# A change to a kernel

A Trainium2 kernel in Tile. Each change is traced through the code before it is run; then its result is given, and at the end why.

## The inputs

From the reference program:

~~~python
D_MODEL = 1024
BATCH = 1
SEQ = 128
DEPTH = 2
DEC_BATCH = 1
DEC_SEQ = 512
PAST_LEN = 256
GRID_W = 64
N_MIXERS = 2
N_HYENA_LAYERS = (DEPTH + 1) // 2
N_ATTN_LAYERS = DEPTH // 2
N_HEADS = 8
N_KV_HEADS = 2
HEAD_DIM = 128
QKV_DIM = (N_HEADS + 2 * N_KV_HEADS) * HEAD_DIM
Q_BLOCK = 128
ROPE_THETA = 10000.0
QK_EPS = 1e-6
HYENA_ORDER = 2
POS_EMB_DIM = 33
FILTER_WIDTH = 64
N_INNER_MLPS = 2
FAST_DECAY_PCT = 0.3
SLOW_DECAY_PCT = 1.5
DECAY_TARGET = 1e-2
MOD_SHIFT = 0.0
D_FF = 2816
LN_EPS = 1e-5
N_MOD = 6
DN_ALPHA = (2 * DEPTH) ** 0.25
DN_BETA = (8 * DEPTH) ** -0.25
kernel_name = 'hybrid_hyena_gqa_diffusion_step'
F32 = jnp.float32
~~~

The reference program's inputs, by name, type and shape:

~~~text
x_prompt: float32 [1, 128, 1024]
x_sample: float32 [1, 512, 1024]
cache_k: float32 [1, 1, 256, 2, 128]
cache_v: float32 [1, 1, 256, 2, 128]
c: float32 [1, 1024]
c_ctx: float32 [1024]
w_mod: float32 [2, 1024, 6144]
b_mod: float32 [2, 6144]
ln_g: float32 [2, 2, 1024]
ln_b: float32 [2, 2, 1024]
hy_in_w: float32 [1, 1024, 3072]
hy_in_b: float32 [1, 3072]
hy_short_w: float32 [1, 3, 3072]
hy_short_b: float32 [1, 3072]
hy_pos_w1: float32 [1, 33, 64]
hy_pos_b1: float32 [1, 64]
hy_pos_w2: float32 [1, 2, 64, 64]
hy_pos_b2: float32 [1, 2, 64]
hy_pos_wout: float32 [1, 64, 2048]
hy_freq: float32 [1, 64]
hy_filt_bias: float32 [1, 1024]
hy_out_w: float32 [1, 1024, 1024]
hy_out_b: float32 [1, 1024]
at_qkv_w: float32 [1, 1024, 1536]
at_qkv_b: float32 [1, 1536]
at_q_gain: float32 [1, 128]
at_k_gain: float32 [1, 128]
at_o_w: float32 [1, 1024, 1024]
at_o_b: float32 [1, 1024]
ff_in_w: float32 [2, 1024, 5632]
ff_in_b: float32 [2, 5632]
ff_conv_w: float32 [2, 3, 5632]
ff_conv_b: float32 [2, 5632]
ff_out_w: float32 [2, 2816, 1024]
ff_out_b: float32 [2, 1024]
~~~

## The kernel

This version passes the check below. Parts that the changes do not touch are left out, as marked.

~~~python
import math
from contextlib import ExitStack
import numpy as np
import concourse.bacc as bacc
import concourse.bass as bass
import concourse.tile as tile
from concourse import bass_utils, mybir
from concourse.masks import make_identity
F32 = mybir.dt.float32
F32R = mybir.dt.float32r
I32 = mybir.dt.int32
AF = mybir.ActivationFunctionType
ALU = mybir.AluOpType
AX = mybir.AxisListType
P = 128
D = 1024
KD = D // P
L = 512
LC = 128
NT = L + LC
FF = 2816
KF = FF // P
WC = 644
WO = 642
C0 = 514
ALPHA = 4.0 ** 0.25
SCALE = 128.0 ** -0.5
# ... lines 28 to 33 stand in the diff
def shape_constants():
    f4 = np.float32
    def pos(n):
        t = np.linspace(0.0, 1.0, n, dtype=f4)[:, None]
        w = (f4(2.0 * math.pi) * np.arange(n, dtype=f4) / f4(n)).astype(f4)
        f = np.linspace(1e-4, 15, 16, dtype=f4)
        ang = (w[:, None] * f[None, :]).astype(f4).astype(np.float64)
        z = np.concatenate([t, np.cos(ang), -np.sin(ang)], -1).astype(f4)
        lo, hi = math.log(1e-2) / 1.5, math.log(1e-2) / 0.3
        deltas = np.abs(np.linspace(lo, hi, D, dtype=f4))
# ... lines 44 to 49 left out
    zpos = np.zeros((P, NT // 2), f4)
    zpos[0:33] = z[:, 0:NT // 2]
    zpos[64:97] = z[:, NT // 2:]
    decay = np.concatenate([dl[perm], dc], 0).reshape(5, P, 4, 256).transpose(1, 2, 0, 3)
# ... lines 54 to 56 left out
    flt = np.stack([np.cos(np.outer(d[0::2], w)), np.cos(np.outer(d[1::2], w)),
# ... lines 58 to 65 left out
    s1 = np.sin(np.outer(np.arange(LC), wc))
    cdft = np.stack([c1, s1, c1.T / LC, -s1.T / LC]).transpose(1, 0, 2).astype(f4)
    rows = np.repeat(np.arange(L // 64), 64).astype(f4)
# ... lines 69 to 78 left out
def laid_out(x):
    def col(a):
        return a.reshape(-1, P).T
    def dup(a):
        return np.concatenate([a, a]).reshape(P, 1)
    parts = [("c", col(x["c"])), ("cc", col(x["c_ctx"])), ("bm0", col(x["b_mod"][0])), ("bm1", col(x["b_mod"][1])),
             ("hv", np.concatenate([col(x["hy_in_b"]), col(x["hy_short_w"]), col(x["hy_short_b"])], 1)),
             ("ln_g", col(x["ln_g"])), ("ln_b", col(x["ln_b"])),
             ("hob", col(x["hy_out_b"])), ("aob", col(x["at_o_b"])), ("fob", col(x["ff_out_b"]))]
    parts += [("fb0", dup(x["hy_pos_b1"][0])), ("fb1", dup(x["hy_pos_b2"][0, 0])), ("fb2", dup(x["hy_pos_b2"][0, 1])),
              ("freq", dup(x["hy_freq"][0]))]
    n = 0
    for k, a in parts:
        COLS[k] = (n, n + a.shape[1])
        n += a.shape[1]
    out = {"cols": np.concatenate([a for _, a in parts], 1)}
# ... lines 95 to 98 left out
        fm[64 * r:64 * r + 64, 1, 64 * r:64 * r + 64] = w2[0]
        fm[64 * r:64 * r + 64, 2 + r, :] = np.concatenate([w2[1], w2[1]], 1)
    out["fmat"] = fm
    wo = x["hy_pos_wout"][0].reshape(64, 2, 4, 256).transpose(0, 2, 1, 3)
    out["wout"] = np.concatenate([wo, wo], 0)
    out["fv"] = np.stack([np.concatenate([col(x["ff_in_b"][l]), col(x["ff_conv_w"][l]), col(x["ff_conv_b"][l])], 1)
                          for l in range(2)])
    out["filt_bias"] = x["hy_filt_bias"]
    xt = np.concatenate([x["x_sample"][0], x["x_prompt"][0]], 0)
    out["xt"] = xt.T.reshape(KD, P, NT).transpose(1, 0, 2)
# ... lines 109 to 115 stand in the diff
    out["qkv"] = x["at_qkv_w"][0].reshape(KD, P, 3, 512).transpose(2, 1, 0, 3)
    out["qkv_b"] = x["at_qkv_b"]
    g = [x["at_k_gain"][0], x["at_q_gain"][0]]
    out["gains"] = np.stack([np.concatenate(g), np.concatenate([a.reshape(64, 2)[:, ::-1].reshape(P) for a in g])])
    out["ck"] = x["cache_k"][0, 0].transpose(2, 1, 0)
    out["cv"] = x["cache_v"][0, 0].reshape(2, P, 256).transpose(1, 0, 2)
    out["ln_g"] = x["ln_g"][1, 1].reshape(1, D)
    out["ln_b"] = x["ln_b"][1, 1].reshape(1, D)
    return out
class TokenPass:
    def __init__(self, b, act, kt, w, nn, toks, lo_eng, before=None, tail=0):
        self.b, self.act, self.kt, self.w, self.nn, self.toks, self.lo_eng = b, act, kt, w, nn, toks, lo_eng
        self.rk, self.wk = 4 // nn, 2 // nn
        self.parts, self.raws, self.ws = {}, {}, {}
        self.before, self.tail = before, tail
        self.order = list(range(kt))
        if before:
            first = (kt - 1) // self.wk * self.wk - 2 * self.wk
            self.order = self.order[first:] + self.order[:first]
        self.next = 0
    def weights(self, k):
        b, g = self.b, k // self.wk
        if g not in self.ws:
            r = k // self.rk
            if r not in self.raws:
                m = min(self.rk, self.kt - r * self.rk)
                raw = b.raw([P, m, self.nn * 512])
# ... lines 143 to 149 left out
    def prep(self, j):
        while self.next <= min(j, self.kt - 1):
            if self.next == 0 and self.before:
                last = max(self.before.ws)
                self.ws = {g: self.before.ws[g] for g in range(last - 2, last + 1)}
            k = self.order[self.next]
            n = 2 if self.before and self.tail and k % 2 == 0 and k + 1 in self.order[self.next + 1:self.next + 2] else 1
            for i in range(n):
                self.parts[k + i] = [self.weights(k + i)]
            for i, p in enumerate(self.act(k, n, self.toks)):
                self.parts[k + i].append(p)
            self.next += n
    def run(self, done, hooks, follow=None):
        b, kt, nn = self.b, self.kt, self.nn
        ahead = 2 if self.tail else 1
        outs = {(i, n): b.ps1() for i in self.toks for n in range(nn)}
        def product(j, i):
            k = self.order[j]
            (wh, wl), parts = self.parts[k]
            ah, al = parts[i]
            for n in range(nn):
                cs = slice(n * 512, (n + 1) * 512)
                b.mm3(outs[i, n], ah, al, wh[:, k % self.wk, cs], wl[:, k % self.wk, cs], j == 0, j == kt - 1)
        for j in range(kt - self.tail):
            self.prep(j + ahead)
            if follow and j + ahead >= kt:
                follow.prep(j + ahead - kt)
            for f in hooks.get(j, ()):
                f()
            for i in self.toks:
                product(j, i)
        self.prep(kt - 1)
        for j in range(kt - self.tail, kt):
            for f in hooks.get(j, ()):
                f()
        for i in self.toks:
            for j in range(kt - self.tail, kt):
                product(j, i)
            done(i, [outs[i, n] for n in range(nn)])
class Build:
    def __init__(self, ctx, tc, io):
        self.ctx, self.tc, self.nc, self.io = ctx, tc, tc.nc, io
        self.n = 0
        self.cst = self.pool(ctx, "cst")
        self.wp = self.pool(ctx, "wp")
        self.sp = self.pool(ctx, "sp")
        self.open_psum()
        self.dram = ctx.enter_context(tc.tile_pool(name="dram", bufs=1, space=bass.MemoryType.DRAM))
    def uid(self, s):
        self.n += 1
        return f"{s}_{self.n}"
    def pool(self, stack, name, side=None, bufs=1, space=None):
        kw = {"space": space} if space else {}
        return stack.enter_context(self.tc.tile_pool(name=name, bufs=bufs, side=side, reuse_waits="tile", **kw))
# ... lines 204 to 206 left out
    def ps1(self):
        return self.p1.tile([P, 512], F32, tag="p1", name=self.uid("p1"))
    def raw(self, shape):
        return self.wp.tile(shape, F32, tag="raw", name=self.uid("raw"), bufs=3)
    def whl(self, shape):
        return self.wp.tile(shape, F32R, tag="whl", name=self.uid("whl"), bufs=6)
    def small(self, shape, dt=F32):
        return self.sp.tile(shape, dt, tag="small", name=self.uid("small"), bufs=5)
    def act_tile(self, shape, dt=F32R):
        return self.sp.tile(shape, dt, tag="act", name=self.uid("act"), bufs=4)
    def tiny(self, shape, tag):
        return self.cst.tile(shape, F32, tag=tag, name=self.uid(tag), bufs=1 if shape[1] > 4 else 2)
    def split(self, full, hi, lo, lo_eng=None):
        self.nc.scalar.copy(out=hi, in_=full)
        (lo_eng or self.nc.vector).tensor_tensor(out=lo, in0=full, in1=hi.bitcast(F32), op=ALU.subtract)
# ... lines 222 to 230 left out
        nc, io, cst = self.nc, self.io, self.cst
        self.cols = cst.tile([P, io["cols"].shape[1]], F32, name="cols")
        nc.sync.dma_start(out=self.cols, in_=io["cols"])
        self.ident = cst.tile([P, P], F32, name="ident")
# ... lines 235 to 246 left out
        self.zs = []
# ... lines 248 to 263 left out
    def mods_units(self, l, rounds, apart=True):
        nc = self.nc
        for r in rounds:
            ps = None
            for k in range(KD):
                if ps is None:
                    ps = self.ps1()
                raw = self.raw([P, 2048])
                nc.sync.dma_start(out=raw, in_=self.io["w_mod"][l, k * P:(k + 1) * P, r * 2048:(r + 1) * 2048])
                for j in range(4):
                    nc.tensor.matmul(ps[32 * j:32 * j + 32, :], lhsT=self.condT[:, k, :],
                                     rhs=raw[:, j * 512:(j + 1) * 512], start=(k == 0), stop=(k == KD - 1),
                                     skip_group_check=True, tile_position=(0, 32 * j))
# ... lines 277 to 293 left out
        ps = self.ps1()
# ... lines 295 to 300 left out
    def derive(self, l):
# ... lines 302 to 315 left out
        self.dv = getattr(self, "dv", {})
        yield
        self.dv[l] = self.to_dram_rows(v[:, 0:n, :], n, f"dv{l}")
    def derive_next(self):
        nc = self.nc
        v = self.cst.tile([P, 3, 8], F32, name="dervn")
        tmp = self.cst.tile([P, 8], F32, tag="dtmp", name="dtmpn", bufs=1)
        nc.vector.tensor_scalar_mul(v[:, 0, :], self.ln_g(0, 1), ALPHA)
        for i in range(2):
            nc.vector.tensor_tensor(out=tmp, in0=self.mod(1, i, 2), in1=self.out_b(1, 0), op=ALU.mult)
            nc.vector.scalar_tensor_tensor(out=v[:, 1 + i, :], in0=self.ln_b(0, 1), scalar=ALPHA, in1=tmp,
                                           op0=ALU.mult, op1=ALU.add)
        yield
        self.dn = self.to_dram_rows(v, 3, "dn")
    def h_scalars(self, g, b, l, shift, scale, name):
        nc = self.nc
        a = self.cst.tile([P, 2, 8], F32, name=name + "a")
        s = self.cst.tile([P, 2, 8], F32, name=name + "b")
        for i in range(2):
            nc.vector.tensor_tensor(out=a[:, i], in0=self.mod(l, i, scale), in1=g, op=ALU.mult)
            nc.vector.tensor_tensor(out=s[:, i], in0=self.mod(l, i, scale), in1=b, op=ALU.mult)
            nc.vector.tensor_tensor(out=s[:, i], in0=s[:, i], in1=self.mod(l, i, shift), op=ALU.add)
        return a, s
    def bcast(self, pool, dram_row, bufs=3):
# ... lines 340 to 351 stand in the diff
        return h[2], h[3], slice((i - 3) * P, (i - 2) * P)
    def make_h(self, x, i, h, a, b):
        nc = self.nc
        hh, hl, cs = self.h_part(h, i)
        c = 1 if i == 4 else 0
        for q in range(2):
            ps = self.ps1()
            full = self.small([P, 4, P])
            for kk in range(4):
                k = 4 * q + kk
                nc.tensor.transpose(out=ps[:, kk * P:(kk + 1) * P], in_=x[:, k * P:(k + 1) * P], identity=self.ident)
            for kk in range(4):
                k = 4 * q + kk
                src = ps[:, kk * P:(kk + 1) * P]
                if k % 2:
                    nc.scalar.activation(full[:, kk, :], src, AF.Identity, bias=b[:, c, k:k + 1], scale=a[:, c, k:k + 1])
                else:
                    nc.vector.tensor_scalar(out=full[:, kk, :], in0=src, scalar1=a[:, c, k:k + 1], scalar2=b[:, c, k:k + 1],
                                            op0=ALU.mult, op1=ALU.add)
            self.split(full, hh[:, 4 * q:4 * q + 4, cs], hl[:, 4 * q:4 * q + 4, cs])
    def rstd(self, var, out, n, eps_col):
        nc = self.nc
        half = self.tiny([P, n], f"ve{n}")
        t = self.tiny([P, n], f"sd{n}")
        nc.vector.tensor_scalar(out=half, in0=var, scalar1=1e-5 if eps_col == 0 else 1e-6, scalar2=0.5, op0=ALU.add, op1=ALU.mult)
        nc.vector.tensor_scalar(out=out.bitcast(I32), in0=half.bitcast(I32), scalar1=-0.5, scalar2=float(0x5F3759DF - 2 ** 22 - 2 ** 31),
                                op0=ALU.mult, op1=ALU.add)
        for _ in range(3):
# ... lines 380 to 385 left out
    def residual(self, ps, x, g, n, eng):
        nc = self.nc
        t = self.small([P, 512])
        cs = slice(n * 512, (n + 1) * 512)
        nc.vector.tensor_tensor(out=t, in0=ps, in1=g[:, cs], op=ALU.mult)
        eng.tensor_tensor(out=x[:, cs], in0=x[:, cs], in1=t, op=ALU.add)
    def layer_stats(self, xs):
        nc, n = self.nc, len(xs)
        mv = self.tiny([P, n, 2], f"mv{n}")
        for i, x in enumerate(xs):
            st = self.tiny([P, 2, 6], "bnst")
# ... lines 397 to 402 left out
    def layer_norms(self, xs, act):
        nc, n = self.nc, len(xs)
        mv, rs = self.layer_stats(xs)
        nm = self.tiny([P, n], f"nm{n}")
# ... lines 407 to 414 left out
    def fm_load(self, w):
        raw = self.raw([P, KD, 256])
        self.nc.sync.dma_start(out=raw, in_=w)
        return raw
    def fm_weights(self, raw, half, spare=False):
        if spare:
            r = []
            for k in (0, 4):
                wh, wl = self.act_tile([P, 4, P]), self.act_tile([P, 4, P])
# ... lines 424 to 426 left out
        wh = self.whl([P, KD, P])
        wl = self.whl([P, KD, P])
        self.split(raw[:, :, half * P:(half + 1) * P], wh, wl, self.nc.gpsimd)
        return [(wh[:, k], wl[:, k]) for k in range(KD)]
    def fm_chunk(self, ws, hh, hl, n):
        ps = self.ps1()
        for k in range(KD):
            self.mm3(ps[:, :n], *ws[k], hh[:, k], hl[:, k], k == 0, k == KD - 1)
        return ps
    def fm_tile(self, raw, half, h):
        ws = self.fm_weights(raw, half)
        return self.fm_chunk(ws, h[0], h[1], 384), self.fm_chunk(ws, h[2], h[3], 256)
    def fm_tiles(self, parts, h, pending):
        ws, a = [], []
        for j, p in enumerate(parts):
            ws.append(self.fm_weights(*p, j == 3))
            a.append(self.fm_chunk(ws[-1], h[0], h[1], 384))
            if j and pending:
                pending.pop(0)()
        return [(x, self.fm_chunk(w, h[2], h[3], 256)) for x, w in zip(a, ws)]
    def conv_tile(self, ps, vec, o, stride, odd=False):
        nc = self.nc
        zs = self.zs[self.nz % 3]
        self.nz += 1
        bias = vec[:, o:o + 1]
        for dst, src in ((zs[:, 1:385], ps[0][:, 0:384]), (zs[:, 385:513], ps[1][:, 0:128]), (zs[:, 515:643], ps[1][:, 128:256])):
            nc.scalar.activation(dst, src, AF.Identity, bias=bias)
        w = [vec[:, stride * (1 + t) + o:stride * (1 + t) + o + 1] for t in range(3)]
        cb = vec[:, 4 * stride + o:4 * stride + o + 1]
        t = self.act_tile([P, WO], F32) if odd else self.small([P, WO])
        nc.gpsimd.tensor_scalar(out=t, in0=zs[:, 1:1 + WO], scalar1=w[1], scalar2=cb, op0=ALU.mult, op1=ALU.add)
        nc.vector.scalar_tensor_tensor(out=t, in0=zs[:, 0:WO], scalar=w[0], in1=t, op0=ALU.mult, op1=ALU.add)
        nc.vector.scalar_tensor_tensor(out=t, in0=zs[:, 2:2 + WO], scalar=w[2], in1=t, op0=ALU.mult, op1=ALU.add)
# ... lines 460 to 470 stand in the diff
                    for j in range(m)]
        return act
    def out_passes(self, act, kt, w):
        v, g = self.nc.vector, self.nc.gpsimd
        if kt == KD:
            p = [self.tm_pass(act, kt, w, 2, LAT3, v)]
# ... lines 477 to 483 stand in the diff
                self.residual(p, xs[i], gates()[1 if i == 4 else 0], n + n0, self.nc.gpsimd if i in (1, 2) else self.nc.vector)
        def last(i, ps):
            done(i, ps, 0 if whole else 1)
        def rest(i, ps):
            last(i, ps)
            if final:
                final(i, *self.layer_stats([xs[i]]), 0)
            else:
# ... lines 492 to 498 stand in the diff
            steps = {at[0]: [lambda: env.extend(self.layer_stats(xs[:3]))]}
        else:
            steps = {at[0]: [lambda: self.layer_norms(xs[:3], True)]}
        for i in range(3):
            steps[at[i + 1]] = [(lambda i=i: final(i, *env, i)) if final else (lambda i=i: finish(i, xs[i]))]
        passes[-1].run(rest, steps)
        return [lambda i=i: finish(i, xs[i]) for i in REST]
    def carry(self, xs, d, eng, tile):
        for r, op, part in ((0, ALU.mult, xs), (1, ALU.add, xs[:4]), (2, ALU.add, xs[4:])):
            t = tile([P, D])
# ... lines 509 to 515 stand in the diff
        u = self.small([P, n])
        for i, w in enumerate(parts):
            ps = self.ps1()
            nc.tensor.matmul(ps[:, 0:320], lhsT=w, rhs=rhs, start=True, stop=True)
            nc.vector.tensor_scalar(out=u[:, 320 * i:320 * i + 320], in0=ps[:, 0:320], scalar1=b, scalar2=self.turns,
                                    op0=ALU.add, op1=ALU.mult)
        t = self.small([P, n])
        nc.vector.tensor_scalar(out=t, in0=u, scalar1=MAGIC, scalar2=-MAGIC, op0=ALU.add, op1=ALU.add)
        nc.vector.tensor_tensor(out=u, in0=u, in1=t, op=ALU.subtract)
        out = self.small([P, n])
        nc.scalar.activation(out, u, AF.Sin, scale=TURN)
        return out
    def filter_mlp(self, fp):
        nc = self.nc
        h = self.sin_layer([self.fm[:, 0]], self.fz, self.vec("fb0"))
        yield
        h = self.sin_layer([self.fm[:, 1]], h, self.vec("fb1"))
        yield
        h = self.sin_layer([self.fm[:, 2], self.fm[:, 3]], h, self.vec("fb2"))
        t = self.small([P, NT], F32R)
        hs = fp.tile([P, NT], F32R, name="hs")
        nc.scalar.copy(out=t[64:128, :], in_=h[64:128, :])
        nc.vector.tensor_copy(out=hs[0:64, :], in_=h[0:64, :])
        nc.vector.tensor_tensor(out=hs[64:128, :], in0=h[64:128, :], in1=t[64:128, :].bitcast(F32), op=ALU.subtract)
        self.hs = hs
    def filter_consts(self, fp):
        nc, io = self.nc, self.io
# ... lines 543 to 550 left out
    def filter_weights(self, fp, g):
        nc, io = self.nc, self.io
        raw = fp.tile([P, 2, 256], F32, tag="wor", name=f"wor{g}", bufs=2)
# ... lines 554 to 591 left out
        for dst, src in self.stores:
            self.nc.sync.dma_start(out=dst, in_=src)
        self.stores = []
    def filter_spectrum(self, fp, g, kst, taps):
# ... lines 596 to 602 left out
        for part in range(2):
# ... lines 604 to 612 left out
            ta = self.small([P, 512])
# ... lines 614 to 622 left out
        for part in range(2):
# ... lines 624 to 630 left out
        for k0 in range(0, KD, 3):
# ... lines 632 to 646 left out
    def hyena(self, h, xy, fill, kst, hy, ready, before):
        nc, io = self.nc, self.io
        raws = {(p, 0): self.fm_load(io["hy_in"][4 * p]) for p in (1, 2)}
# ... lines 650 to 665 left out
        def conv(part, g, half, ps=None):
# ... lines 667 to 688 left out
        def turn(q, half):
# ... lines 690 to 692 left out
            for b in range(4):
                v = q.pt[b // 2].rearrange("p (e c) -> p e c", e=2)
                nc.tensor.transpose(out=v[:, b % 2, half * P:(half + 1) * P], in_=q.eo[half][:, b // 2, (b % 2) * P:(b % 2 + 1) * P],
                                    identity=self.ident)
# ... lines 697 to 706 left out
        def spectrum(g, q):
# ... lines 708 to 717 left out
            def product(o, ka, a, kb, b, op):
                m1 = self.small([P, 512])
                m2 = self.small([P, 512])
                nc.vector.tensor_tensor(out=m1, in0=a, in1=K[:, ka], op=ALU.mult)
                nc.vector.tensor_tensor(out=m2, in0=b, in1=K[:, kb], op=ALU.mult)
                nc.vector.tensor_tensor(out=m1, in0=m1, in1=m2, op=op)
                self.split(m1, zh[:, o].rearrange("p f c -> p (f c)"), zl[:, o].rearrange("p f c -> p (f c)"))
# ... lines 725 to 748 left out
        def inverse(g, z, x0s):
            zh, zl, yc = z
            for half in range(2):
                ct = 2 * g + half
                cs = slice(half * P, (half + 1) * P)
# ... lines 754 to 772 left out
        for g in range(4):
            q = begin(g)
            if g == 3:
                for _ in fill:
                    pass
                next(ready)
            if g == 0:
                first = self.fm_tiles([tile_of(1, 0, 0), tile_of(2, 0, 0), tile_of(1, 0, 1)], h, [])
            else:
                first = [None] * 3
            t1 = conv(1, g, 0, first[0])
            tv = conv(2, g, 0, first[1])
            gated(q, 0, t1, tv)
            if g:
                inverse(g - 1, z[g - 1], x0s[g - 1])
            t1 = conv(1, g, 1, first[2])
            turn(q, 0)
            tv = conv(2, g, 1)
            gated(q, 1, t1, tv)
            x0s[g] = [conv(0, g, 0)]
            turn(q, 1)
            x0s[g].append(conv(0, g, 1))
            if g == 3:
                next(ready, None)
# ... lines 797 to 829 stand in the diff
        vh = ap.tile([P, 6, 256], F32R, name="vh")
        vl = ap.tile([P, 6, 256], F32R, name="vl")
        qT = oT
        kc = ap.tile([P, 2, P], F32, name="kc")
        vc = ap.tile([P, 256], F32, name="vc")
        st = ExitStack()
        rp = self.pool(st, "rope")
        gains, tabs, qb = [], [], {}
        def bias(c0):
            qb[c0] = rp.tile([P, 512], F32, tag="qkvb", name=f"qkvb{c0}", bufs=2)
            nc.sync.dma_start(out=qb[c0], in_=io["qkv_b"][:, c0:c0 + 512].broadcast_to([P, 512]))
        def prepare():
            bias(1024)
            bias(0)
# ... lines 844 to 856 stand in the diff
                tabs.append((ta, tb))
        def caches():
            cv = self.small([P, 2, 256])
            nc.sync.dma_start(out=cv, in_=io["cv"])
            self.split(cv, vh[:, 4:6], vl[:, 4:6])
            ck = self.small([P, 2, 256])
            nc.sync.dma_start(out=ck, in_=io["ck"])
            self.split(ck, kTh[:, :, 512:768], kTl[:, :, 512:768])
        def act(k, m, toks):
            r = {}
            for i in toks:
                hh, hl, c = self.h_part(h, i)
                r[i] = (hh[:, k, c], hl[:, k, c])
            return [r]
        zb = {}
        def biased(c0):
            def done(i, ps):
                z = self.small([P, 4, P])
                nc.vector.tensor_tensor(out=z.rearrange("p h d -> p (h d)"), in0=ps[0], in1=qb[c0], op=ALU.add)
                zb[c0, i] = z
            return done
        scales = {}
        def scratch(c0, nh):
            if c0 == 512:
                t = rp.tile([P, 512], F32, tag="qkvb", name=self.uid("qkvb"), bufs=2)
                return t.rearrange("p (h d) -> p h d", h=nh)
            return self.act_tile([P, nh, P], F32)
        sums = {}
# ... lines 885 to 902 left out
        def normed(z, nh, i, isk, rs, c0):
# ... lines 904 to 907 left out
            ta, tb = tabs[isk]
# ... lines 909 to 979 left out
        ps = [self.tm_pass(act, KD, w[2], 1, LAT3, v)]
# ... lines 981 to 991 left out
        with ExitStack() as st2:
# ... lines 993 to 1028 left out
            def turned(u, pr, ph, pl):
                for b in range(2):
# ... lines 1031 to 1034 left out
                    cs = slice((u % 2) * P, (u % 2 + 1) * P)
# ... lines 1036 to 1046 left out
            late = None
            for u in range(32):
# ... lines 1049 to 1056 left out
                if late:
                    values(*late)
                    late = None
                if u % 2 == 1:
                    late = (u, ph, pl)
            values(*late)
        self.open_psum()
    def run(self, outs):
        nc, tc, io = self.nc, self.tc, self.io
        self.setup()
        hstack, xyst, hyst = (ExitStack() for _ in range(3))
        h = self.open_h(hstack)
        kst = {}
        with ExitStack() as st:
# ... lines 1071 to 1078 left out
            ws = self.filter_weights(fp, 0)
# ... lines 1080 to 1085 left out
            ws, rounds = {}, {0: (2, 1, 1, 0), 1: (1, 0, 1, 0)}
            def at(g, spot):
                if (g, spot) in ((0, 0), (1, 0), (1, 3)):
                    w = len(ws) + 1
                    ws[w] = self.filter_weights(fp, w)
                for _ in range(rounds.get(g, (0,) * 4)[spot]):
                    next(m0, None)
                if (g, spot) == (2, 2):
                    self.first_h(h)
            for g in range(4):
                spec = self.filter_spectrum(fp, g, kst, taps)
                at(g, 0)
                next(spec)
                at(g, 1)
                if g < 3:
                    taps = self.filter_taps(fp, g + 1, ws[g + 1])
                at(g, 2)
                next(spec, None)
                at(g, 3)
            self.store()
        xyp = self.pool(xyst, "xyp")
        xy = xyp.tile([P, KD, NT], F32, name="xy")
        hy = self.pool(hyst, "hy")
        act = self.act_split(xy, {i: i * P for i in range(5)})
        passes = self.out_passes(act, KD, io["hy_out"])
        last = self.hyena(h, xy, self.mods_units(0, (1, 2)), kst, hy, self.derive(0), lambda: passes[0].prep(1))
# ... lines 1112 to 1127 stand in the diff
            for i in range(2):
                nc.sync.dma_start(out=gb[i], in_=self.dv[0][7 + i:8 + i, :].broadcast_to([P, D]))
            for i in range(5):
                nc.sync.dma_start(out=xs[i], in_=io["xr"][i * P:(i + 1) * P, :])
                b = gb[1 if i == 4 else 0]
                nc.scalar.activation(xs[i], xs[i], AF.Copy, scale=ALPHA)
                nc.gpsimd.tensor_tensor(out=xs[i], in0=xs[i], in1=b, op=ALU.add)
        def hook():
# ... lines 1136 to 1157 stand in the diff
                y2 = env["bc"].tile([P, D], F32, name="lnb")
                nc.sync.dma_start(out=y2, in_=io["ln_b"].broadcast_to([P, D]))
                def final(i, mv, rs, c):
                    out = outs[0] if i == 4 else outs[1][i * P:(i + 1) * P, :]
                    for n in range(2):
                        cs = slice(n * 512, (n + 1) * 512)
                        x = xs[i][:, cs]
# ... lines 1165 to 1195 stand in the diff
    io = {n[3:]: nc.dram_tensor(n, a.shape, mybir.dt.from_np(a.dtype), kind="ExternalInput").ap() for n, a in arrays.items()}
    outs = [nc.dram_tensor(f"out_{i}", s, F32, kind="ExternalOutput").ap() for i, s in enumerate(_OUTS)]
    with tile.TileContext(nc) as tc, ExitStack() as ctx:
        Build(ctx, tc, io).run(outs)
    r = bass_utils.run_bass_kernel_spmd(nc, [arrays], core_ids=[0])
    got = [r.results[0][f"out_{i}"] for i in range(4)]
    return (got[0].reshape(1, LC, D), got[1].reshape(1, L, D),
            got[2].reshape(1, 1, LC, 2, P), got[3].reshape(1, 1, LC, 2, P))
~~~

## The check

Each version is built for the chip and then run in the instruction-level simulator with its race detector on. The run must end, and the outputs must be finite and agree with the reference within bounds. A version can fail by a data race, a semaphore race, a deadlock, NaN or inf, wrong values, a read of memory that it has not written, or a refusal by the build. The simulator fills memory that was never written with NaN and refuses most reads of bytes that still belong to an earlier tile. Tile gives a tile its slot at its first write; tiles of one tag take their slots in the order in which the code first writes them, while other ready work may be reordered; a deadlock over slots is found when the kernel is built. The race detector takes semaphore waits and drains, with what follows from them, as order. Queue order serves between TensorE's matmuls and transposes, except in the row-tile case below; on another engine it does not order a compute instruction's write after an earlier compute instruction's read, whatever the distance. It also counts as data races, when nothing orders them, two engines on one PSUM bank and 32-partition quadrant, reads included; two matmuls from different row tiles of one tiling mode into one bank and quadrant; and two Pool instructions in which different Q7 cores both read or both write the same 16 partitions, the cores being counted from each operand's start partition. A wait on an engine's compute instruction covers its earlier compute instructions. Most reads of SBUF or PSUM bytes last written under another tensor's name are refused, padding included.

## Change 1, to the kernel above

~~~diff
--- before.py
+++ after.py
@@ -28,6 +28,8 @@
 TWO_PI = 2.0 * math.pi
 MAGIC = 1.5 * 2.0 ** 23
 TURN = float(np.nextafter(np.float32(TWO_PI), np.float32(0.0)))
+HT = NT // 2
+RES = 8
 LAT3 = (0, 1, 2)
 REST = (3, 4)
 ALL5 = (0, 1, 2, 3, 4)
@@ -109,7 +111,7 @@
     out["xr"] = xt
     out["w_mod"] = x["w_mod"]
     out["hy_in"] = x["hy_in_w"][0].reshape(KD, P, 12, 256).transpose(2, 1, 0, 3)
-    out["ff_in"] = x["ff_in_w"].reshape(2, KD, P, KF, 256).transpose(0, 3, 2, 1, 4)
+    out["ff_in"] = x["ff_in_w"].reshape(2, KD, P, 2, KF, P).transpose(0, 4, 2, 3, 1, 5)
     out["hy_out"] = x["hy_out_w"][0].reshape(KD, P, D).transpose(1, 0, 2)
     out["at_o"] = x["at_o_w"][0].reshape(KD, P, D).transpose(1, 0, 2)
     out["ff_out"] = x["ff_out_w"].reshape(2, KF, P, 2, 512).transpose(0, 3, 2, 1, 4)
@@ -340,12 +342,55 @@
         t = pool.tile([P, D], F32, tag="bc", name=self.uid("bc"), bufs=bufs)
         self.nc.sync.dma_start(out=t, in_=dram_row.broadcast_to([P, D]))
         return t
-    def open_h(self, stack, ffn=None):
+    def open_h(self, stack):
         hp = self.pool(stack, self.uid("hp"), side="right")
-        if ffn is not None:
-            self.fv = hp.tile([P, 220], F32, name=f"fv{ffn}")
-            self.nc.sync.dma_start(out=self.fv, in_=self.io["fv"][ffn])
         return tuple(hp.tile([P, KD, n], F32R, name=self.uid(s)) for s, n in (("hhA", 384), ("hlA", 384), ("hhB", 256), ("hlB", 256)))
+    def open_b(self, stack):
+        hp = self.pool(stack, self.uid("hp"), side="right")
+        return {b: tuple(hp.tile([P, 4, HT], F32R, name=self.uid(f"b{b}{s}")) for s in "hl")
+                for b in ("11", "21", "22", "t1", "t2", "t3", "t4")}
+    def make_full(self, x, i, full, a, b):
+        nc = self.nc
+        c = 1 if i == 4 else 0
+        for q in range(2):
+            ps = self.ps1()
+            for kk in range(4):
+                k = 4 * q + kk
+                nc.tensor.transpose(out=ps[:, kk * P:(kk + 1) * P], in_=x[:, k * P:(k + 1) * P], identity=self.ident)
+            for kk in range(4):
+                k = 4 * q + kk
+                src, dst = ps[:, kk * P:(kk + 1) * P], full[:, k, i * P:(i + 1) * P]
+                if k % 2:
+                    nc.scalar.activation(dst, src, AF.Identity, bias=b[:, c, k:k + 1], scale=a[:, c, k:k + 1])
+                else:
+                    nc.vector.tensor_scalar(out=dst, in0=src, scalar1=a[:, c, k:k + 1], scalar2=b[:, c, k:k + 1],
+                                            op0=ALU.mult, op1=ALU.add)
+    def blocks_left(self, full, B):
+        for b, k0 in (("11", 0), ("21", 4)):
+            for k in (0, 2):
+                self.split(full[:, k0 + k:k0 + k + 2, 0:HT], B[b][0][:, k:k + 2], B[b][1][:, k:k + 2])
+    def blocks_right(self, full, B):
+        nc = self.nc
+        def q(i, j, k):
+            return full[:, 4 * i + k:4 * i + k + 2, j * HT:(j + 1) * HT]
+        def cut(b, k, src, eng=None):
+            self.split(src, B[b][0][:, k:k + 2], B[b][1][:, k:k + 2], eng)
+        t2 = {}
+        for k in (0, 2):
+            nc.vector.tensor_tensor(out=q(0, 0, k), in0=q(0, 1, k), in1=q(0, 0, k), op=ALU.subtract)
+            t2[k] = self.small([P, 2, HT])
+            nc.vector.tensor_tensor(out=t2[k], in0=q(1, 1, k), in1=q(0, 0, k), op=ALU.subtract)
+            nc.gpsimd.tensor_tensor(out=q(0, 1, k), in0=q(1, 1, k), in1=q(0, 1, k), op=ALU.subtract)
+            cut("t2", k, t2[k])
+        for k in (0, 2):
+            cut("t3", k, q(0, 1, k), nc.gpsimd)
+        for k in (0, 2):
+            cut("t1", k, q(0, 0, k))
+        for k in (0, 2):
+            nc.vector.tensor_tensor(out=q(1, 0, k), in0=q(1, 0, k), in1=t2[k], op=ALU.subtract)
+            cut("t4", k, q(1, 0, k))
+        for k in (0, 2):
+            cut("22", k, q(1, 1, k), nc.gpsimd)
     def h_part(self, h, i):
         if i < 3:
             return h[0], h[1], slice(i * P, (i + 1) * P)
@@ -460,11 +505,11 @@
         return t
     def tm_pass(self, act, kt, w, nn, toks, lo_eng, before=None, tail=0):
         return TokenPass(self, act, kt, w, nn, toks, lo_eng, before, tail)
-    def act_split(self, full, offs):
+    def act_split(self, full, offs, more=None):
         def act(k, m, toks):
             lo = offs[toks[0]]
             n = offs[toks[-1]] + P - lo
-            src = full[:, k:k + m, lo:lo + n]
+            src = more[k][:, 0:m, lo:lo + n] if more and k in more else full[:, k:k + m, lo:lo + n]
             th, tl = self.act_tile([P, m, n]), self.act_tile([P, m, n])
             self.split(src, th, tl)
             return [{i: (th[:, j, offs[i] - lo:offs[i] - lo + P], tl[:, j, offs[i] - lo:offs[i] - lo + P]) for i in toks}
@@ -477,7 +522,7 @@
             return p + [self.tm_pass(act, kt, w, 2, REST, g, p[0], 3)]
         p = [self.tm_pass(act, kt, w[0], 1, ALL5, v), self.tm_pass(act, kt, w[1], 1, LAT3, v)]
         return p + [self.tm_pass(act, kt, w[1], 1, REST, g, p[1], 4)]
-    def out_projection(self, passes, xs, gates, finish, hooks=None, final=None):
+    def out_projection(self, passes, xs, gates, finish, hooks=None, final=None, early=None):
         whole = len(passes) == 2
         def done(i, ps, n0=0):
             for n, p in enumerate(ps):
@@ -492,7 +537,7 @@
                 self.layer_norms([xs[i]], False)
         at = (0, 2, 4, 6) if whole else (0, 5, 10, 15)
         if not whole:
-            passes[0].run(done, {}, passes[1])
+            passes[0].run(done, early or {}, passes[1])
         passes[-2].run(last, hooks or {}, passes[-1])
         if final:
             env = []
@@ -509,7 +554,7 @@
             self.nc.sync.dma_start(out=t, in_=d[r:r + 1, :].broadcast_to([P, D]))
             for x in part:
                 eng.tensor_tensor(out=x, in0=x, in1=t, op=op)
-            yield
+                yield
     def sin_layer(self, parts, rhs, b):
         nc = self.nc
         n = len(parts) * 320
@@ -797,33 +842,161 @@
                 before()
             z[g] = spectrum(g, q)
         return lambda: inverse(3, z[3], x0s[3])
-    def ffn_in(self, l, h, hid, fill, pending, late, ready, ahead):
+    def ffn_in(self, l, B, full, res, spill, fill, pending, ready, ahead):
         nc = self.nc
         w = self.io["ff_in"][l]
-        for j in range(0, KF, 2):
-            if j >= 14:
-                next(late, None)
-            rg = self.fm_load(w[j // 2])
-            rv = self.fm_load(w[11 + j // 2])
-            parts = [(rg, 0), (rv, 0), (rg, 1), (rv, 1)]
-            got = self.fm_tiles(parts, h, pending) if j == 0 else []
-            for half in range(2):
-                o = j + half
-                pg, pv = (got[2 * half + t] if 2 * half + t < len(got) else None for t in range(2))
-                pg = pg or self.fm_tile(rg, half, h)
-                for _ in range(2 if o in (3, 5, 7, 9, 11, 13) else 1):
-                    next(fill, None)
-                tg = self.conv_tile(pg, self.fv, o, 44)
-                nc.scalar.activation(tg, tg, AF.Gelu_apprx_tanh)
-                pv = pv or self.fm_tile(rv, half, h)
-                if o >= KF - 2:
-                    for f in ready:
-                        next(f, None)
-                if o == KF - 1:
-                    ahead()
-                tv = self.conv_tile(pv, self.fv, 22 + o, 44, True)
-                nc.vector.tensor_tensor(out=hid[:, o, :], in0=tg, in1=tv, op=ALU.mult)
-    def attention(self, h, hstack, ap, oT, outs, pending):
+        st = ExitStack()
+        wp = self.pool(st, self.uid("sw"))
+        self.fv = wp.tile([P, 220], F32, name=f"fv{l}")
+        nc.sync.dma_start(out=self.fv, in_=self.io["fv"][l])
+        raws, ws, bank, part, zs, mid = {}, {}, {}, {}, {}, {}
+        def load(o):
+            if o < KF:
+                raws[o] = self.raw([P, 2, KD, P])
+                nc.sync.dma_start(out=raws[o], in_=w[o])
+        def half(shape):
+            return wp.tile(shape, F32R, tag="sw", name=self.uid("sw"), bufs=4)
+        def first_rows(o):
+            if o < KF:
+                h, lo = half([P, KD, P]), half([P, KD, P])
+                self.split(raws[o][:, 0], h, lo, nc.gpsimd)
+                ws[o] = {"11": (h[:, 0:4], lo[:, 0:4]), "12": (h[:, 4:8], lo[:, 4:8])}
+        def last_block(o):
+            if o < KF:
+                ws[o]["22"] = self.act_tile([P, 4, P]), self.act_tile([P, 4, P])
+                self.split(raws[o][:, 1, 4:8], *ws[o]["22"])
+        def sums(o, early):
+            if o >= KF:
+                return
+            r = raws[o]
+            a11, a12, a21, a22 = r[:, 0, 0:4], r[:, 0, 4:8], r[:, 1, 0:4], r[:, 1, 4:8]
+            tt = nc.vector.tensor_tensor
+            if early:
+                tt(out=a22, in0=a21, in1=a22, op=ALU.add)
+                tt(out=a21, in0=a11, in1=a21, op=ALU.subtract)
+            else:
+                tt(out=a11, in0=a22, in1=a11, op=ALU.subtract)
+                tt(out=a12, in0=a12, in1=a11, op=ALU.subtract)
+        def sum_parts(o):
+            if o < KF:
+                r = raws.pop(o)
+                for j, names in ((0, ("s2", "s3")), (4, ("s4", "s1"))):
+                    h, lo = self.whl([P, 2, 4, P]), self.whl([P, 2, 4, P])
+                    self.split(r[:, :, j:j + 4], h, lo, nc.gpsimd)
+                    for i, n in enumerate(names):
+                        ws[o][n] = h[:, i], lo[:, i]
+        def product(o, b, a, t, first=False):
+            if first:
+                bank[o, b] = self.ps1()
+            out = bank[o, b][:, 0:HT]
+            (wh, wl), (bh, bl) = ws[o][a], B[t]
+            for k in range(4):
+                for n, (x, y) in enumerate(((wh, bh), (wh, bl), (wl, bh))):
+                    nc.tensor.matmul(out, lhsT=x[:, k], rhs=y[:, k], start=first and k == 0 and n == 0, stop=k == 3 and n == 2,
+                                     skip_group_check=True)
+        def start(o):
+            product(o, "x", "11", "11", True)
+            product(o, "y", "12", "21", True)
+        def keep(o, b, n, col):
+            t = wp.tile([P, HT], F32, tag="sx", name=self.uid("sx"), bufs=3)
+            nc.scalar.activation(t, bank[o, b][:, 0:HT], AF.Identity, bias=self.fv[:, col:col + 1])
+            part[o, n] = t
+        def pieces(z, c):
+            return [(z[:, 1:321], slice(0, HT))] if c == 0 else [(z[:, 321:513], slice(0, 192)), (z[:, 515:643], slice(192, HT))]
+        def joined(o, z, c, b, n):
+            for dst, cs in pieces(z, c):
+                nc.vector.tensor_tensor(out=dst, in0=bank[o, b][:, cs], in1=part[o, n][:, cs], op=ALU.add)
+        def rows(o):
+            zs[o] = [self.zs[(2 * o + i) % 3] for i in range(2)]
+        def tap(o, i):
+            c = o + KF * i
+            t = self.small([P, WO])
+            wv, cb = self.fv[:, 88 + c:89 + c], self.fv[:, 176 + c:177 + c]
+            if i:
+                nc.scalar.activation(t, zs[o][i][:, 1:1 + WO], AF.Identity, bias=cb, scale=wv)
+            else:
+                nc.gpsimd.tensor_scalar(out=t, in0=zs[o][i][:, 1:1 + WO], scalar1=wv, scalar2=cb, op0=ALU.mult, op1=ALU.add)
+            mid[o, i] = t
+        def sides(o, i):
+            c, t, z = o + KF * i, mid[o, i], zs[o][i]
+            for j in (0, 2):
+                nc.vector.scalar_tensor_tensor(out=t, in0=z[:, j:j + WO], scalar=self.fv[:, 44 * (1 + j) + c:44 * (1 + j) + c + 1], in1=t,
+                                               op0=ALU.mult, op1=ALU.add)
+        def gate(o):
+            nc.scalar.activation(mid[o, 0], mid[o, 0], AF.Gelu_apprx_tanh)
+        def hidden(o):
+            g, v = mid.pop((o, 0)), mid.pop((o, 1))
+            if o < RES:
+                nc.vector.tensor_tensor(out=res[:, o], in0=g, in1=v, op=ALU.mult)
+            else:
+                nc.vector.tensor_tensor(out=g, in0=g, in1=v, op=ALU.mult)
+                nc.sync.dma_start(out=spill[o - RES], in_=g)
+        n0 = 3
+        for o in range(n0):
+            load(o)
+        for o in range(2):
+            first_rows(o)
+        last_block(0)
+        start(0)
+        pending.pop(0)()
+        start(1)
+        pending.pop(0)()
+        sums(0, True)
+        sums(0, False)
+        self.blocks_right(full, B)
+        sum_parts(0)
+        first_rows(2)
+        start(2)
+        for o in range(KF):
+            rows(o)
+            if o >= n0:
+                product(o, "x", "11", "11", True)
+            keep(o, "x", "s1", o)
+            if o:
+                tap(o - 1, 0)
+                sides(o - 1, 1)
+                sides(o - 1, 0)
+            if o >= n0:
+                product(o, "y", "12", "21", True)
+            if o + 1 >= n0:
+                first_rows(o + 1)
+            joined(o, zs[o][0], 0, "y", "s1")
+            if o:
+                gate(o - 1)
+            product(o, "x", "s2", "t2")
+            last_block(o + 1)
+            keep(o, "x", "s2", KF + o)
+            if o:
+                hidden(o - 1)
+            sums(o + 1, True)
+            for _ in range(2 if o in (3, 5, 7, 9, 11, 13) else 1):
+                next(fill, None)
+            product(o, "v", "s3", "t3", True)
+            keep(o, "v", "s7", KF + o)
+            sums(o + 1, False)
+            product(o, "x", "s1", "t1")
+            joined(o, zs[o][1], 1, "x", "s7")
+            sum_parts(o + 1)
+            load(o + 3)
+            product(o, "v", "22", "t4")
+            joined(o, zs[o][1], 0, "v", "s2")
+            tap(o, 1)
+            if o >= KF - 1:
+                for f in ready:
+                    next(f, None)
+            product(o, "x", "s4", "22")
+            for dst, cs in pieces(zs[o][0], 1):
+                nc.scalar.activation(dst, bank[o, "x"][:, cs], AF.Identity, bias=self.fv[:, o:o + 1])
+        ahead()
+        for f in ready:
+            next(f, None)
+        tap(KF - 1, 0)
+        sides(KF - 1, 1)
+        sides(KF - 1, 0)
+        gate(KF - 1)
+        hidden(KF - 1)
+        st.close()
+    def attention(self, h, hstack, ap, oT, outs, pending, flat):
         nc, io, tc = self.nc, self.io, self.tc
         kTh = ap.tile([P, 2, 768], F32R, name="kTh")
         kTl = ap.tile([P, 2, 768], F32R, name="kTl")
@@ -844,13 +1017,12 @@
             cs, sn = self.act_tile([P, 4, P], F32), self.act_tile([P, 4, P], F32)
             nc.sync.dma_start(out=cs, in_=io["k_rope"][:, 0])
             nc.sync.dma_start(out=sn, in_=io["k_rope"][:, 1])
-            g = rp.tile([P, 2, P], F32, name="gains")
+            g = flat[:, 2048:2048 + 2 * P].rearrange("p (a d) -> p a d", a=2)
             gs = self.act_tile([P, 2, P], F32)
             for t, j in ((g, 0), (gs, 1)):
                 nc.sync.dma_start(out=t.rearrange("p a d -> p (a d)"), in_=io["gains"][j:j + 1].broadcast_to([P, 2 * P]))
-            for t, nm in enumerate(("k", "q")):
-                ta = rp.tile([P, 4, P], F32, name=f"{nm}ta")
-                tb = rp.tile([P, 4, P], F32, name=f"{nm}tb")
+            for t in range(2):
+                ta, tb = (flat[:, 512 * j:512 * j + 512].rearrange("p (i d) -> p i d", i=4) for j in (2 * t, 2 * t + 1))
                 nc.gpsimd.tensor_tensor(out=ta, in0=cs, in1=g[:, t:t + 1].broadcast_to([P, 4, P]), op=ALU.mult)
                 nc.gpsimd.tensor_tensor(out=tb, in0=sn, in1=gs[:, t:t + 1].broadcast_to([P, 4, P]), op=ALU.mult)
                 gains.append(g[:, t:t + 1])
@@ -1112,16 +1284,25 @@
         hstack.close()
         xp = self.pool(self.ctx, "xp", side="right")
         xs = [xp.tile([P, D], F32, name=f"x{i}") for i in range(5)]
+        hr = self.pool(self.ctx, "hr", side="right")
+        def open_res(l):
+            r = hr.tile([P, RES * WO], F32, tag="hr", name=f"hr{l}")
+            return r.rearrange("p (k t) -> p k t", k=RES), r[:, 0:KD * NT].rearrange("p (k t) -> p k t", k=KD), r
+        res, full, _ = open_res(0)
         hstack, bst = ExitStack(), ExitStack()
         env = {}
         def open_ln(dram, row, fields, ffn=None):
             env["bc"] = self.pool(bst, self.uid("bc"))
             env["gates"] = [self.bcast(env["bc"], dram[row + i:row + i + 1, :], 2 if fields else 3) for i in range(2)]
             if fields:
-                env["h"] = self.open_h(hstack, ffn)
+                env["h"] = self.open_h(hstack) if ffn is None else self.open_b(hstack)
                 env["a"], env["b"] = self.h_scalars(*fields)
         def finish(i, x):
             self.make_h(x, i, env["h"], env["a"], env["b"])
+        def finish_ffn(i, x):
+            self.make_full(x, i, full, env["a"], env["b"])
+            if i == 2:
+                self.blocks_left(full, env["h"])
         with ExitStack() as st:
             gp = self.pool(st, "gbp", side="right")
             gb = [gp.tile([P, D], F32, name=f"gb{i}") for i in range(2)]
@@ -1136,22 +1317,32 @@
             last()
             hyst.close()
             open_ln(self.dv[0], 0, (self.ln_g(0, 0), self.ln_b(0, 0), 0, 3, 4, "s01"), 0)
-        pending = self.out_projection(passes, xs, lambda: env["gates"], finish, {3: [hook]})
+        pending = self.out_projection(passes, xs, lambda: env["gates"], finish_ffn, {3: [hook]})
         bst.close()
         xyst.close()
-        late = self.carry(xs, self.dv[0][4:7], nc.vector, self.raw)
         for l in range(2):
-            hst = ExitStack()
-            hid = self.pool(hst, f"hid{l}").tile([P, KF, WO], F32, name=f"hid{l}")
-            act = self.act_split(hid, {0: 0, 1: P, 2: 2 * P, 3: 3 * P, 4: C0})
+            spill = self.dram.tile([KF - RES, P, WO], F32, name=f"spill{l}")
+            hst, more = ExitStack(), {}
+            act = self.act_split(res, {0: 0, 1: P, 2: 2 * P, 3: 3 * P, 4: C0}, more)
             passes = self.out_passes(act, KF, io["ff_out"][l])
             fill = self.mods_units(1, (0, 1, 2)) if l == 0 else iter(())
             ready = [self.derive(1), self.derive_next()] if l == 0 else []
-            self.ffn_in(l, env["h"], hid, fill, pending, late, ready, lambda: passes[0].prep(0))
+            self.ffn_in(l, env["h"], full, res, spill, fill, pending, ready, lambda: passes[0].prep(0))
             hstack.close()
+            late = self.carry(xs, self.dv[l][4:7], nc.vector, self.raw)
+            back = self.pool(hst, f"back{l}")
+            def reload(k):
+                t = back.tile([P, 2, WO], F32, name=f"back{l}_{k}")
+                nc.sync.dma_start(out=t, in_=spill[k - RES:k - RES + 2].rearrange("k p t -> p k t"))
+                more[k], more[k + 1] = t, t[:, 1:2]
+            hooks = {}
+            for j in range((KF - RES) // 2):
+                hooks.setdefault(j, []).append(lambda j=j: reload(RES + 2 * j))
+            for j in range(KF - 12):
+                hooks.setdefault(8 + j, []).append(lambda: next(late, None))
             if l == 0:
                 open_ln(self.dv[0], 2, (self.ln_g(0, 1), self.ln_b(0, 1), 1, 0, 1, "s10"))
-                pending = self.out_projection(passes, xs, lambda: env["gates"], finish)
+                pending = self.out_projection(passes, xs, lambda: env["gates"], finish, None, None, hooks)
             else:
                 open_ln(self.dv[1], 2, None)
                 y1 = self.bcast(env["bc"], io["ln_g"])
@@ -1165,31 +1356,30 @@
                         nc.vector.scalar_tensor_tensor(out=x, in0=x, scalar=mv[:, c, 0:1], in1=y1[:, cs], op0=ALU.subtract, op1=ALU.mult)
                         nc.vector.scalar_tensor_tensor(out=x, in0=x, scalar=rs[:, c:c + 1], in1=y2[:, cs], op0=ALU.mult, op1=ALU.add)
                         nc.sync.dma_start(out=out[:, cs], in_=x)
-                self.out_projection(passes, xs, lambda: env["gates"], None, None, final)
+                self.out_projection(passes, xs, lambda: env["gates"], None, None, final, hooks)
             bst.close()
             hst.close()
             if l == 1:
                 break
+            res, full, flat = open_res(1)
             ast = ExitStack()
             oT = self.pool(ast, "oTp").tile([P, 8, NT], F32, name="oT")
             with ExitStack() as st:
-                self.attention(env["h"], hstack, self.pool(st, "ap"), oT, outs, pending)
+                self.attention(env["h"], hstack, self.pool(st, "ap"), oT, outs, pending, flat)
             def carry_dn():
-                with ExitStack() as st:
-                    pool = self.pool(st, "vb")
-                    for _ in self.carry(xs, self.dn, nc.gpsimd, lambda s: pool.tile(s, F32, tag="vb", name=self.uid("vb"), bufs=2)):
-                        pass
+                rows = iter([full[:, 2 * i:2 * i + 2].rearrange("p k t -> p (k t)")[:, 0:D] for i in range(3)])
+                for _ in self.carry(xs, self.dn, nc.gpsimd, lambda s: next(rows)):
+                    pass
             open_ln(self.dv[1], 0, (self.ln_g(1, 0), self.ln_b(1, 0), 1, 3, 4, "s11"), 1)
             act = self.act_split(oT, {i: i * P for i in range(5)})
-            pending = self.out_projection(self.out_passes(act, KD, io["at_o"]), xs, lambda: env["gates"], finish,
+            pending = self.out_projection(self.out_passes(act, KD, io["at_o"]), xs, lambda: env["gates"], finish_ffn,
                                           {0: [carry_dn]})
-            late = self.carry(xs, self.dv[1][4:7], nc.vector, self.raw)
             bst.close()
             ast.close()
         self.psum_stack.close()
 _OUTS = [(LC, D), (L, D), (LC, 256), (LC, 256)]
 def kernel(**inputs):
-    nc = bacc.Bacc("TRN2", target_bir_lowering=False, num_devices=1)
+    nc = bacc.Bacc("TRN2", target_bir_lowering=False, num_devices=1, dynamic_dma_scratch_size=1024)
     arrays = laid_out({n: np.asarray(a) for n, a in inputs.items()})
     arrays.update(shape_constants())
     arrays = {f"in_{n}": np.ascontiguousarray(a) for n, a in arrays.items()}
~~~

### Trace

1. Hunks in order.
   - `HT=320` and `RES=8` are added. `ff_in` becomes [2, 22, P, 2, 8, P].
   - `open_b` makes 14 F32R tiles [P,4,320]. `make_full` writes `full`, and `blocks_left` and `blocks_right` fill them from `full`.
   - `act_split` gains `more`, `out_projection` gains `early`, and `carry` yields once per x.
   - `ffn_in` is rewritten: tags raw, sw (4), sx (3), whl, act, small, p1; rows `zs`; DRAM `spill`.
   - Attention keeps its rope tables in `flat`.
   - `run` adds pool `hr`, `back` tiles, hooks and `carry_dn` rows. The DMA scratch becomes 1024.

2. Weight layout. `reshape(2, KD, P, 2, KF, P).transpose(0, 4, 2, 3, 1, 5)` gives l, o, p, gate/value, k, column. `w[o]` is [P,2,8,128], the shape of the raw tile, 8192 bytes. Other raw uses, [P,2048] and [P,8,256], are 8192 bytes as well.

3. Right-hand algebra. Is each block formed from unmodified inputs?
   - q(0,0) becomes T1 = B12-B11, t2 = B22-T1, and only then q(0,1) becomes T3 = B22-B12. q(1,0) becomes B21-T2, which is -T4.
   - B11 and B21 were split earlier by `blocks_left`, which runs at `i == 2`, when columns 0:384 are present. Both `pending.pop(0)()` calls (tokens 3 and 4) precede `blocks_right`.

4. Left-hand algebra.
   - `sums`: a22 = S1 = A21+A22, a21 = S3 = A11-A21, a11 = S2 = S1-A11, a12 = S4 = A12-S2. `sum_parts` names ("s2","s3") over columns 0:4 and ("s4","s1") over 4:8, matching those places.
   - Raw A11 and A12 are copied by `first_rows`, raw A22 by `last_block`. For o=0 and 1, `first_rows` stands before the loop, and for o=2 just before `start(2)`. For o=3 it stands in trip 2, ahead of `sums(3, True)`. `last_block(o + 1)` also precedes `sums(o + 1, True)`.

5. Products, for trip 0.
   - x = P1, kept as s1 with the gate bias; y = P2, so joined C11.
   - x += S2T2, kept as s2 with the value bias. v = S3T3, kept as s7. x += S1T1, joined with s7: C22.
   - v += A22(-T4), joined with s2: C21. x += S4B22 gives C12, with the gate bias added on the final copy.
   - Every result carries exactly one bias. Columns 1:321, 321:513 and 515:643 give 320+192+128 = 640 tokens; the pads stay untouched.

6. PSUM state. Only the first product into a bank has `start=True`, and later ones accumulate on the same 320 columns. The Trainium skill says a synchronised read of a partial sum amid a group is allowed and that last_mm has no observable effect. Do ACT or DVE reads collide with the next matmul? Tile tracks these by bank and serializes engines on one bank, so `keep` is ordered before the next product. `joined` has one PSUM input; `part` is SBUF.

7. Bank count.
   - Before the loop: 0x, 0y, two for token 3, 1x, 1y, two for token 4, then 2x, 2y. The token banks are consumed at once.
   - Trip 0 at the fill: x0, x1, y1, x2, y2 and the fill's accumulator are six, v0 the seventh. Lines 204-206, which size p1, are left out. From trip 3 on, few are live.

8. Slots.
   - raw (3): loads 0, 1, 2. `sum_parts(0)` frees one; trip 0's fill uses it; `sum_parts(1)` frees another before `load(3)`. In trip 3, raws 4 and 5 are live and two fill units follow each other in the third slot.
   - whl (6): at `sum_parts(o+1)` the s2/s3 pair of o is finished, its s4/s1 pair is live: 2+4 = 6, exactly fitting.
   - act (4): 22(o) and 22(o+1) make four; `last_block(o+2)` stands after the product with 22(o).
   - sw (4): `first_rows(2)` stands after `start(0)`; `first_rows(3)` after `start(1)`.
   - sx (3): s1, s2 and s7, with s1 read before the next trip's keep. small (5): two mids, or two t2.

9. Rows. o=0 uses zs 0,1; o=1 uses 2,0; o=2 uses 1,2. In trip 1 row 0 is rewritten by `joined(..., 1, "x", "s7")`, written after `sides(0, 0)`; row 2 is free at the first join. The last trip's taps come after the loop, with nothing rewriting its rows.

10. Taps. Centre 88+c, sides 44+c and 132+c, bias 176+c match 44+132+44 = 220 columns. The Pool tap reads SBUF only, and all operands start at partition 0, so its Q7 cores do not cross.

11. `full` and `res` share the tile `hr0`. Is `res[:, 0]` written over `full` too soon? `hidden(0)` comes in trip 1, after `blocks_right` has read everything; the WAR is tracked on one tile. `hr1`, bufs 1, is opened after layer 0's passes have read `hr0`. The closure `finish_ffn` sees the rebound `full`, and layer 0's pending calls have already run by then.

12. Spill. o=8..21 go to 14 DRAM slots. `reload` runs at j=0..6 for k=8..20, while `prep` first asks for k=8 at j=7. Pairs start on even k, so t[:,0:2] is right; an odd k uses `t[:, 1:2]` with m=1. The DRAM tile is a tracked tile. Seven `back` tiles have seven names, like `x{i}`.

13. Carry: 5+4+1 = 10 yields, and hooks 8..17 give 10 calls, ending before `done` of `passes[0]` at j=21. Its raw tile lives five trips, beside at most two weight tiles. `ready` still gets two calls, the fill still 28.

14. `flat` views: 4*512+256 = 2304 columns, within 5136. `carry_dn` rows are 1024 of each 1280-column pair, DMA-written before the reads; `make_full` writes `full` later.

15. Space at the mixers' output phase: xs 20480, hr 20544, B 71680, xy or oT 20480, bc 8192, wp 49152, sp 9*2592 = 23328 with slots padded to 32 bytes, together 213856 bytes. With 224 KiB less 1024, 14496 are left for `cst`; `zs` at 7776, if there, plus small vectors seem to fit. Part of `cst` is left out, so the total cannot be closed. The FFN phase comes to 206304.

16. Weighing: the riskiest places are the exactly filled whl ring, closed by the s3 and s1 products standing before `sum_parts(o + 1)`, and the space of step 15, left open by unseen lines. No failing line was found, so the forecast is that the check passes.

Verdict before the run: it passes the check (chance of passing: 79 in 100).

### Result

The version passed the check. It also gave the right result on a Trainium2 chip.

## Why change 1 passed

A near version read memory that it had not written, or went out of bounds:

~~~text
RuntimeError: Attempt to read data for sbuf tensor modsT1_86 (id: 11) accessed memory that's uninitialized
~~~

From that version to this one:

~~~diff
--- before.py
+++ after.py
@@ -970,5 +970,5 @@
                 hidden(o - 1)
             sums(o + 1, True)
-            for _ in range(2 if o in (3, 7) else 1):
+            for _ in range(2 if o in (3, 5, 7, 9, 11, 13) else 1):
                 next(fill, None)
             product(o, "v", "s3", "t3", True)
~~~

The easiest place to break is the background filler. `fill = self.mods_units(1, (0, 1, 2)) if l == 0 else iter(())` builds layer 1's modulation values, and it advances only when `ffn_in` calls `next(fill, None)`. Nothing printed in this path drains it afterwards; the `for _ in fill` loop stands only in `hyena`.

The line that keeps it right is `for _ in range(2 if o in (3, 5, 7, 9, 11, 13) else 1):`. Over 22 trips it gives 22 + 6 = 28 steps. All of them are issued before `ready` is advanced in the last trip, since the fill call stands above `if o >= KF - 1:`. The removed loop had the same six doubled trips, so the rewrite keeps the budget.

The near version doubled only trips 3 and 7: 22 + 2 = 24 steps. The printed loops alone have 3 rounds of 8 weight tiles, which is 24, and the lines that follow them are left out. The message names `modsT1_86`, read uninitialized. The reader is likely `derive(1)`, advanced from `ready`. Since 24 steps fail and 28 pass, the need lies above 24 and at most at 28; the yields themselves are not printed.

The rule comes from the code and the message: a generator's writes exist only for the steps taken before the reader is issued.

The trace in hindsight. The forecast was right. Step 13 holds the deciding count, "the fill still 28", but only as a closing remark. It did not say that the steps must finish `modsT1` before `ready` reads it, nor that a smaller count would leave it unwritten. Step 16 instead named the whl ring and the space as the riskiest places.

Two details are false. Step 9 puts the last trip's taps after the loop, while `tap(o, 1)` stands inside it, and only the gate tap and the sides come after. Step 16 says the s3 and s1 products close the whl ring, while the pair that is freed holds s2 and s3, as step 8 has it; s1 shares its tiles with s4, which is still to be read. Step 7 rested on the left-out lines that size p1, and step 15 on the unseen part of `cst`; the passing build and run settle that both fit in this version. Whether the 28 steps of step 13 are enough also depends on the left-out yields of `mods_units`; the two runs bound the need to 25 to 28 steps.

To carry over. When a loop that drives a generator by a fixed number of `next` calls is rewritten, count the calls made before the first reader of what the generator writes, and compare them with all its steps, finishing steps included.
